# A change to a kernel

A Trainium2 kernel in raw Bass. Each change is traced through the code before it is run; then its result is given, and at the end why.

## The inputs

From the reference program:

~~~python
D_MODEL = 1024
BATCH = 1
SEQ = 512
DEPTH = 1
CONV_WIDTH = D_MODEL // 2
CONV_K = 3
GLA_HEADS = 4
GLA_DV = (D_MODEL // 2) // GLA_HEADS
GLA_DK = GLA_DV // 2
GLA_K = GLA_HEADS * GLA_DK
GLA_V = GLA_HEADS * GLA_DV
GLA_GATE_RANK = 16
GLA_TAU = 16.0
GLA_CHUNK = 64
MIX_WIDTH = CONV_WIDTH + GLA_V
IN_COLS = 3 * CONV_WIDTH + 2 * GLA_K + 2 * GLA_V + GLA_GATE_RANK
PEER_HEADS = 8
PEER_N_KEYS = 128
PEER_N_EXPERTS = PEER_N_KEYS * PEER_N_KEYS
PEER_TOPK = 16
PEER_QDIM = 256
PEER_HALF = PEER_QDIM // 2
PEER_BLOCK = 128
LN_EPS = 1e-5
RMS_EPS = 1e-6
kernel_name = "hybrid_conv_gla_peer_deepnorm_adaln"
_drawn_inputs = setup_inputs
def setup_inputs(seed: int = 0) -> dict:
    key = jax.random.key(seed)
    ks = jax.random.split(key, 20)
    beta = (8.0 * DEPTH) ** -0.25
    f32 = jnp.float32
    nrm = lambda k, shape, s: (jax.random.normal(k, shape, f32) * s)
    return {
        "x": nrm(ks[0], (BATCH, SEQ, D_MODEL), 1.0),
        "c": nrm(ks[1], (BATCH, D_MODEL), 1.0),
        "w_mod": nrm(ks[2], (D_MODEL, 6 * D_MODEL), 0.5 * D_MODEL ** -0.5),
        "b_mod": nrm(ks[3], (6 * D_MODEL,), 0.02),
        "w_in": nrm(ks[4], (D_MODEL, IN_COLS), D_MODEL ** -0.5),
        "conv_w": nrm(ks[5], (CONV_K, CONV_WIDTH), CONV_K ** -0.5),
        "gla_gate_up": nrm(ks[6], (GLA_GATE_RANK, GLA_K), GLA_GATE_RANK ** -0.5),
        "gla_gate_bias": nrm(ks[7], (GLA_K,), 0.1),
        "gla_norm_g": 1.0 + nrm(ks[8], (GLA_V,), 0.02),
        "w_out": nrm(ks[9], (MIX_WIDTH, D_MODEL), beta * MIX_WIDTH ** -0.5),
        "ln1_g": 1.0 + nrm(ks[10], (D_MODEL,), 0.02),
        "ln1_b": nrm(ks[11], (D_MODEL,), 0.02),
        "peer_wq": nrm(ks[12], (D_MODEL, PEER_HEADS * PEER_QDIM), D_MODEL ** -0.5),
        "peer_subkeys": nrm(ks[13], (PEER_HEADS, 2, PEER_N_KEYS, PEER_HALF), PEER_HALF ** -0.5),
        "peer_u": nrm(ks[14], (PEER_N_EXPERTS, D_MODEL), D_MODEL ** -0.5),
        "peer_v": nrm(ks[15], (PEER_N_EXPERTS, D_MODEL), beta),
        "ln2_g": 1.0 + nrm(ks[16], (D_MODEL,), 0.02),
        "ln2_b": nrm(ks[17], (D_MODEL,), 0.02),
    }
def setup_inputs(seed=0):
    import zlib
    import numpy as np
    out = dict(_drawn_inputs(seed))
    spreads = {}
    factors = {'gla_norm_g': 3.039, 'ln2_g': 2.868, 'ln2_b': 2.874}
    for name, (base, spread) in spreads.items():
        noise = np.random.default_rng([zlib.crc32(name.encode()), seed]).standard_normal(out[name].shape)
        drawn = base * np.exp(spread * noise) if base else spread * noise
        out[name] = __import__('jax').numpy.asarray(drawn.astype(out[name].dtype))
    for name, factor in factors.items():
        out[name] = (out[name] * factor).astype(out[name].dtype)
    return out
~~~

## The kernel

This version passes the check below. Parts that the changes do not touch are left out, as marked.

~~~python
from contextlib import ExitStack
import concourse.bass as bass
from concourse import mybir
F32 = mybir.dt.float32
U32 = mybir.dt.uint32
ALU = mybir.AluOpType
ACT = mybir.ActivationFunctionType
P = 128
LN_EPS = 1e-5
RMS_EPS = 1e-6
GLA_TAU = 16.0
CHUNK = 64
TOPK = 16
RING = 8
STEP = 4
LOWEST = -3.0e38
def build(nc, x, c, w_mod, b_mod, w_in, conv_w, gla_gate_up, gla_gate_bias, gla_norm_g, w_out,
          ln1_g, ln1_b, peer_wq, peer_subkeys, peer_u, peer_v, ln2_g, ln2_b, out):
    _, SEQ, D = x.shape
    KC = D // P
    NB = SEQ // P
    CW = conv_w.shape[1]
    CC = CW // P
    RANK, GK = gla_gate_up.shape
    GV = gla_norm_g.shape[0]
    GH = GV // P
    GP = GK // P
    DK = GK // GH
    NCH = SEQ // CHUNK
    HEADS, _, NKEYS, HALF = peer_subkeys.shape
    QD = 2 * HALF
    NG = HEADS * NB
    ALPHA = 2.0 ** 0.25
    assert NB == 4 and HALF == P and NKEYS == P
    ctx = ExitStack()
    with ctx:
        def sb(name, shape, dt=F32):
            return ctx.enter_context(nc.sbuf_tensor(name, shape, dt))
        def psum(name):
            return ctx.enter_context(nc.psum_tensor(name, [P, 1024], F32))
        def sem(name):
            return ctx.enter_context(nc.semaphore(name))
        u_ring = sb("u_ring", [P, RING, D])
        v_ring = sb("v_ring", [P, RING, D])
        x_sb = sb("x_sb", [P, NB, D])
        hT = sb("hT", [P, KC, SEQ])
        h2 = sb("h2", [P, NB, D])
        mixT = sb("mixT", [P, KC, SEQ])
        rows = sb("rows", [P, 6 * D])
# ... lines 50 to 61 stand in the diff
        modc = sb("modc", [P, 2 * KC])
        gate_up = sb("gate_up", [RANK, GK])
        w_ring = u_ring[:, :, :].rearrange("p a b -> p (a b)").rearrange("p (s k c) -> p s k c", s=4, k=KC)
        m_ring = v_ring[:, :, :].rearrange("p a b -> p (a b)").rearrange("p (s c) -> p s c", s=4)
        wout = v_ring
        h2f = h2[:, :, :].rearrange("p a b -> p (a b)")
        cgate = h2f[:, 0:CC * SEQ].rearrange("p (c t) -> p c t", c=CC)
        uconv = h2f[:, CC * SEQ:2 * CC * SEQ].rearrange("p (c t) -> p c t", c=CC)
        q_ = mid[:, 0:1024].rearrange("p (c t) -> p c t", c=GP)
        k_ = mid[:, 1024:2048].rearrange("p (c t) -> p c t", c=GP)
        v_ = mid[:, 2048:4096].rearrange("p (b e) -> p b e", b=NB)
# ... lines 73 to 88 stand in the diff
            n = 1
            for s in shape:
                n *= s
# ... lines 92 to 116 left out
        dots = small([2, TOPK])
# ... lines 118 to 120 left out
        mv = small([2])
        std = small([1])
        rstd = small([1])
# ... lines 124 to 126 left out
        lng, lnb = rows[:, 0:D], rows[:, D:2 * D]
        gate1, shift2, scale2, gate2 = (rows[:, D * i:D * (i + 1)] for i in (2, 3, 4, 5))
        pa, pb, pc, pd = psum("pa"), psum("pb"), psum("pc"), psum("pd")
        bank = [t[:, 512 * i:512 * (i + 1)] for t in (pa, pb, pc, pd) for i in range(2)]
        yps = [pa, pb]
# ... lines 132 to 137 left out
        s_lnr = sem("ln_rows_landed")
        s_ln2r = sem("ln2_rows_landed")
        s_wo = sem("w_out_landed")
        s_wq = sem("wq_landed")
        s_u = [sem(f"u_landed{i}") for i in range(RING)]
# ... lines 143 to 154 left out
        s_job = sem("projection_in_psum")
        s_ja = sem("projection_copied_by_scalar")
        s_jv = sem("projection_read_by_vector")
        s_rb = sem("mod_rows_in_psum")
        s_rbe = sem("mod_rows_ready")
        s_z = sem("gate_in_psum")
        s_gs = sem("gate_step_of_scalar")
        s_gv = sem("gate_step_of_vector")
        s_klp = sem("klT_in_psum")
        s_klt = sem("klT_ready")
        s_kv = sem("kv_in_psum")
        s_st = sem("state_ready")
        s_at = sem("scores_of_attention_in_psum")
        s_am = sem("attention_masked")
        s_o = sem("o_in_psum")
        s_sq = sem("o_squared")
        s_ms = sem("mean_square_in_psum")
# ... lines 172 to 177 stand in the diff
        s_lnz = sem("w_out_product_read")
        s_h2 = sem("h2_ready")
        s_tp = sem("h2_transposed")
        s_tpe = sem("h2T_ready")
        s_skp = sem("subkeys_transposed")
        s_ske = sem("subkeysT_ready")
# ... lines 184 to 190 left out
        s_dot = sem("dot_done")
# ... lines 192 to 195 left out
        s_yr = sem("y_read")
        s_fin = sem("result_ready")
        WT = 256
        tiles = [12, 6, 7, 8, 9, 10, 11, 2, 4, 0, 3, 5, 1]
        q_tile, k_tile, v_tile, r_tile, g_tile = 6, 7, 8, 10, 12
        jobs = []
        for n, t in enumerate(tiles):
# ... lines 203 to 210 left out
            else:
                kind = ("cb", "cc", "ch")[t // 2]
                jobs += [(n, kind, 2 * (t % 2) + i) for i in range(2)]
        by_vector = ("cb", "ch")
        read_by, counts = [], {"a": 0, "v": 0}
        for _, kind, _ in jobs:
# ... lines 217 to 222 stand in the diff
        def mod_tile(i):
            return (i, 0) if i < KC else ((i - KC) // 2, 2 * D * (1 + (i - KC) % 2))
        block = ctx.enter_context(nc.Block())
        @block.sync
        def _(sp):
            sp.dma_start(prow[0:8, :], c.rearrange("a (k p) -> (a k) p", p=P)).then_inc(s_par, 16)
            sp.dma_start(prow[8:10, :], gla_gate_bias.rearrange("(k p) -> k p", p=P)).then_inc(s_par, 16)
            sp.dma_start(prow[10:14, :], gla_norm_g.rearrange("(k p) -> k p", p=P)).then_inc(s_par, 16)
            sp.dma_start(prow[14:26, :], conv_w.rearrange("j (k p) -> (j k) p", p=P)).then_inc(s_par, 16)
# ... lines 232 to 250 left out
            sp.dma_start(gate_up[:, :], gla_gate_up).then_inc(s_wq, 16)
# ... lines 252 to 254 left out
            for n in range(4, len(tiles)):
                for _ in range(6 if n == 4 else 4):
                    if i < MT:
# ... lines 258 to 266 stand in the diff
                    sp.dma_start(lnb, ln1_b.partition_broadcast(P)).then_inc(s_lnr, 16)
# ... lines 268 to 280 stand in the diff
            sp.wait_ge(s_out, 16 * NB)
        @block.gpsimd
        def _(pool):
            nc.gpsimd.memset(rows[:, :], 0.0).then_inc(s_zero, 1)
# ... lines 285 to 291 stand in the diff
            nc.gpsimd.affine_select(out=ident[:, :], in_=ident[:, :], compare_op=ALU.not_equal, fill=1.0,
# ... lines 293 to 299 stand in the diff
                pool.indirect_dma_start(ring, None, table[:, :],
                                        bass.IndirectOffsetOnAxis(ap=idx_col, axis=0)).then_inc(landed, 16)
            def slot(h, b, g, u=True, v=True):
                first = isinstance(g, int) and g < 2
                if u:
                    pool.wait_ge(s_idx, g + 1)
                    pool.nop(nofuse=True)
                for s in range(TOPK):
                    if u and s % STEP == 0 and not (g is 0 and s < RING):
                        pool.wait_ge(s_dot, 16 * g + s + STEP - RING)
                        pool.nop(nofuse=True)
                    if u:
                        gather(u_ring[:, s % RING, :], peer_u, idx[:, b, s:s + 1], s_u[s % RING])
                    if v and s == 0 and first:
                        pool.wait_ge(s_wop, NB)
                        pool.nop(nofuse=True)
                    if v and s % STEP == 0 and not (first and s < RING):
                        pool.wait_ge(s_vu, 16 * (g - 1) + s + STEP - RING)
# ... lines 318 to 325 stand in the diff
            slot(HEADS, 0, NG, u=False)
        @block.scalar
        def _(act):
            def copy(dst, src):
                return nc.scalar.activation(dst, src, ACT.Copy)
# ... lines 331 to 333 left out
            nc.scalar.activation(siluc[:, :], pcol[:, 0:KC], ACT.Silu).then_inc(s_col, 1)
# ... lines 335 to 339 left out
            nc.scalar.activation(modc[:, KC:2 * KC], bank[7][:, KC:2 * KC], ACT.Identity, bias=1.0).then_inc(s_mce, 1)
            act.drain()
            for k in range(KC):
                nc.scalar.activation(hT[:, k, :], hT[:, k, :], ACT.Identity, bias=modc[:, k:k + 1],
                                     scale=modc[:, KC + k:KC + k + 1]).then_inc(s_h, 1)
            def mod_rows():
                for j in range(8):
                    act.wait_ge(s_rb, j + 1)
# ... lines 348 to 375 stand in the diff
                    copy(q_[:, i, :], src).then_inc(s_ja, 1)
                elif kind == "k":
                    copy(k_[:, i, :], src).then_inc(s_ja, 1)
                elif kind == "v":
                    copy(v_[:, 2 * i[1]:2 * i[1] + 2, WT * i[0]:WT * (i[0] + 1)],
                         src.rearrange("p (b e) -> p b e", b=2)).then_inc(s_ja, 1)
                elif kind == "r":
# ... lines 383 to 402 stand in the diff
            def copy_subkeys(h):
# ... lines 404 to 416 stand in the diff
            def softmax_top(g, par):
                act.wait_ge(s_top, g + 1)
# ... lines 419 to 427 stand in the diff
                nc.scalar.activation(act_[:, b % 2, :], dots[:, b % 2, :], ACT.Gelu).then_inc(s_gel, 1)
                act.wait_ge(s_coef, g + 1)
                for s in range(TOPK):
                    if not first:
                        act.wait_ge(s_vu, 16 * (g - 1) + s + 1)
                    nc.scalar.activation(diag[:, s, :], ident[:, :], ACT.Copy,
                                         scale=coef[:, b % 2, s:s + 1]).then_inc(s_diag, 1)
            def next_head(h):
# ... lines 436 to 444 stand in the diff
                    next_head(1)
            with act.Fori(1, HEADS - 1) as h:
                for b in range(NB):
# ... lines 448 to 456 left out
        def _(dve):
            dve.wait_ge(s_col, 1)
            dve.wait_ge(s_bmod, 16)
            for i in range(MT):
                k, col = mod_tile(i)
                dve.wait_ge(s_m[i % 4], 16 * (i // 4 + 1))
                acc = rows[:, col:col + 2 * D]
# ... lines 464 to 474 stand in the diff
            bch = gx1.rearrange("p (n t) -> p n t", t=CHUNK)
# ... lines 476 to 503 stand in the diff
                    nc.vector.scalar_tensor_tensor(out=y[:, back:SEQ], in0=uconv[:, i, 0:SEQ - back],
                                                   scalar=tap[2 - back], in1=y[:, back:SEQ],
                                                   op0=ALU.mult, op1=ALU.add)
# ... lines 507 to 521 stand in the diff
            def mask(hd):
                dve.wait_ge(s_at, hd + 1)
                if hd >= 2:
                    dve.wait_ge(s_o, hd - 1)
                keep = causal[:, :].bitcast(U32).unsqueeze(1).to_broadcast((P, NB, P))
                nc.vector.copy_predicated(attn[:, hd % 2], keep,
# ... lines 528 to 534 stand in the diff
                dve.drain()
                y = mixT[:, CC + hd, :]
                nc.vector.tensor_tensor(y, bank[4 + hd % 2], rms[:, hd % 2, :], ALU.mult)
# ... lines 538 to 558 stand in the diff
                nc.vector.bn_aggr(mv, stats)
                dve.drain()
                nc.vector.tensor_scalar(mv[:, 1:2], mv[:, 1:2], LN_EPS, None, ALU.add).then_inc(s_lv, 1)
# ... lines 562 to 579 stand in the diff
                nc.vector.max_index(where[:, 0:8], best_[:, 0:8], values)
                last = nc.vector.match_replace(out=rest_, in_to_replace=best_[:, 0:8], in_values=values,
                                               imm_value=LOWEST)
# ... lines 583 to 587 left out
            def select(g, b):
# ... lines 589 to 615 left out
                nc.vector.scalar_tensor_tensor(out=idx[:, b, :], in0=keys[:, :, 0], scalar=float(NKEYS),
                                               in1=keys[:, :, 1], op0=ALU.mult, op1=ALU.add).then_inc(s_idx, 1)
                dve.drain()
            def add_y(g, b, into_new):
                dve.wait_ge(s_vu, 16 * g + 16)
                y = yps[b % 2][:, :]
                if into_new:
# ... lines 623 to 659 stand in the diff
                for b in range(NB):
                    g = h * NB + b
                    slot(h, b, g)
# ... lines 663 to 673 left out
        def _(pe):
# ... lines 675 to 689 left out
            mm.then_inc(s_mc, 1)
            def mod_rows():
                pe.wait_ge(s_mu, MT)
                for j in range(8):
                    if j >= 2:
                        pe.wait_ge(s_rbe, j - 1)
                    nc.tensor.matmul(bank[6 + j % 2], ones[:, :], rows[:, 2 * D + 512 * j:2 * D + 512 * (j + 1)],
                                     start=True, stop=True).then_inc(s_rb, 1)
            def gates():
                pe.wait_ge(s_wq, 16)
# ... lines 700 to 717 stand in the diff
                    lo = 0 if kind == "glr" else P * (j - first_job[n])
# ... lines 719 to 746 stand in the diff
            def scores_of(hd):
                i, lo = hd // 2, DK * (hd % 2)
# ... lines 749 to 754 left out
                mm.then_inc(s_at, 1)
            def outputs_of(hd):
                i, lo = hd // 2, DK * (hd % 2)
                pe.wait_ge(s_am, hd + 1)
                pe.wait_ge(s_st, i + 1)
                if hd >= 2:
                    pe.wait_ge(s_mix, hd - 1)
                o = bank[4 + hd % 2]
                for b in range(NB):
                    mm = nc.tensor.matmul(o[:, b * P:(b + 1) * P], v_[:, b, hd * P:(hd + 1) * P],
                                          attn[:, hd % 2, b, :], start=True, stop=False, skip_group_check=True)
# ... lines 766 to 794 stand in the diff
                for p in range(2):
                    mm = nc.tensor.matmul(sps[b % 2][:, p, :], qT[:, p, b * P:(b + 1) * P], skT[:, p, :],
                                          start=True, stop=True)
                mm.then_inc(s_sc, 1)
            def subkeys(h):
                pe.wait_ge(s_wq, 16 * (2 * h + 3))
# ... lines 801 to 828 stand in the diff
                                              hT[:, k, b * P:(b + 1) * P], start=k == 0, stop=k == KC - 1)
                mm.then_inc(s_qp, 1)
                pe.wait_ge(s_qe, b + 1)
                scores(b, b)
            def next_head(h):
                subkeys(h)
                pe.wait_ge(s_ske, h + 1)
# ... lines 836 to 840 left out
            def weigh(g, b):
                if not (isinstance(g, int) and g < 2):
                    pe.wait_ge(s_yr, g - 1)
                for s in range(TOPK):
                    pe.wait_ge(s_diag, 16 * g + s + 1)
                    pe.wait_ge(s_v[s % RING], 16 * (2 * g + s // RING + 1))
                    for half in range(2):
                        mm = nc.tensor.matmul(yps[b % 2][:, 512 * half:512 * (half + 1)], diag[:, s, :],
# ... lines 849 to 856 stand in the diff
                if b == 2:
                    pe.wait_ge(s_qe, NB + 1)
# ... lines 859 to 894 left out
~~~

## The check

Each version is built for the chip and then run in the instruction-level simulator with its race detector on. The run must end, and the outputs must be finite and agree with the reference within bounds. A version can fail by a data race, a semaphore race, a deadlock, NaN or inf, wrong values, a read of memory that it has not written, or a refusal by the build. The simulator fills memory that was never written with NaN and refuses most reads of bytes that still belong to an earlier tile. The race detector takes semaphore waits and drains, with what follows from them, as order. Queue order serves between TensorE's matmuls and transposes, except in the row-tile case below; on another engine it does not order a compute instruction's write after an earlier compute instruction's read, whatever the distance. It also counts as data races, when nothing orders them, two engines on one PSUM bank and 32-partition quadrant, reads included; two matmuls from different row tiles of one tiling mode into one bank and quadrant; and two Pool instructions in which different Q7 cores both read or both write the same 16 partitions, the cores being counted from each operand's start partition. A wait on an engine's compute instruction covers its earlier compute instructions. Most reads of SBUF or PSUM bytes last written under another tensor's name are refused, padding included.

## Change 1, to the kernel above

~~~diff
--- before.py
+++ after.py
@@ -50,12 +50,10 @@
         mid = sb("mid", [P, 6656])
         gx = sb("gx", [P, 3 * 1024])
         wq_sb = sb("wq_sb", [P, KC, QD])
-        sk_sb = sb("sk_sb", [P, 2, HALF])
-        skT = sb("skT", [P, 2, NKEYS])
+        misc = sb("misc", [P, 2 * SEQ])
         ident = sb("ident", [P, P])
         ones = sb("ones", [P, P])
         causal = sb("causal", [P, P])
-        restart = sb("restart", [P, SEQ])
         prow = sb("prow", [32, P])
         pcol = sb("pcol", [P, 32])
         siluc = sb("siluc", [P, KC])
@@ -73,16 +71,19 @@
         r_ = mid[:, 4096:6144].rearrange("p (h t) -> p h t", h=GH)
         glr = mid[0:RANK, 6144:6656]
         gx0, gx1, gx2 = (gx[:, 1024 * i:1024 * (i + 1)] for i in range(3))
-        uf = u_ring[:, :, :].rearrange("p a b -> p (a b)")
-        klT = uf[:, 0:1024].rearrange("p (c b d) -> p c b d", c=GP, b=NB)
-        state = uf[:, 1024:1024 + GP * (NCH - 1) * P].rearrange("p (c n e) -> p c n e", c=GP, n=NCH - 1)
-        attn = uf[:, 3072:4096].rearrange("p (i b t) -> p i b t", i=2, b=NB)
-        sq = uf[:, 4096:5120].rearrange("p (i t) -> p i t", i=2)
-        rms = uf[:, 5120:6144].rearrange("p (i t) -> p i t", i=2)
+        restart = misc[:, SEQ:2 * SEQ]
+        attn = misc[:, :].rearrange("p (i b t) -> p i b t", i=2, b=NB)
+        wqf = wq_sb[:, :, :].rearrange("p k c -> p (k c)")
+        klT = wqf[:, 0:1024].rearrange("p (c b d) -> p c b d", c=GP, b=NB)
+        state = [wqf[:, o:o + (NCH - 1) * P].rearrange("p (n e) -> p n e", e=P) for o in (1024, 0)]
+        sq = gx1.rearrange("p (i t) -> p i t", i=2)
+        rms = gx2.rearrange("p (i t) -> p i t", i=2)
         diag = mid[:, 0:2048].rearrange("p (s t) -> p s t", s=TOPK)
         ln_t = mid[:, 2048:3072]
-        ln_o = mid[:, 3072:4096]
+        fold_tmp = mixT[:, KC - 2:KC, :].rearrange("p k t -> p (k t)")
         qT = mid[:, 4096:5120].rearrange("p (a t) -> p a t", a=2)
+        sk_sb = misc[:, 0:2 * HALF].rearrange("p (a n) -> p a n", a=2)
+        skT = misc[:, 2 * HALF:4 * HALF].rearrange("p (a n) -> p a n", a=2)
         yacc = mixT[:, :, :].rearrange("p a b -> p (a b)").rearrange("p (b d) -> p b d", b=NB)
         at = [0]
         def small(shape, dt=F32):
@@ -172,6 +173,9 @@
         s_msv = sem("mean_square_read")
         s_rt = sem("rms_root_ready")
         s_mix = sem("mix_ready")
+        s_wg = sem("w_out_rows_gated")
+        s_fold = sem("h2_rows_folded")
+        s_x1 = sem("x1_ready")
         s_wop = sem("w_out_product_in_psum")
         s_lv = sem("ln_variance_ready")
         s_ls = sem("ln_std_ready")
@@ -217,6 +221,9 @@
             e = "v" if kind in by_vector else "a"
             counts[e] += 1
             read_by.append((e, counts[e]))
+        n_attn = sum(kind not in ("cb", "cc", "ch") for _, kind, _ in jobs)
+        job_bank = [j % 4 if j < n_attn else (j - n_attn) % 2 for j in range(len(jobs))]
+        before = [max((m for m in range(j) if job_bank[m] == job_bank[j]), default=None) for j in range(len(jobs))]
         first_job = [min(j for j, job in enumerate(jobs) if job[0] == n) for n in range(len(tiles))]
         last_job = [max(j for j, job in enumerate(jobs) if job[0] == n) for n in range(len(tiles))]
         MT = 3 * KC
@@ -258,9 +265,6 @@
                         load_mod(i)
                         i += 1
                 load_win(n)
-                if n == 5:
-                    sp.dma_start(wq_sb[:, :, :], peer_wq[:, 0:QD].rearrange("(k p) c -> p k c", p=P)).then_inc(s_wq, 16)
-                    sp.dma_start(sk_sb[:, :, :], peer_subkeys[0].rearrange("a n d -> n a d")).then_inc(s_wq, 16)
                 if n == 7:
                     sp.wait_ge(s_mce, 1)
                     sp.dma_start(lng, ln1_g.partition_broadcast(P)).then_inc(s_lnr, 16)
@@ -268,13 +272,16 @@
                 if n == 9:
                     sp.wait_ge(s_mu, MT)
                     sp.dma_start(wout[:, :, :], w_out.rearrange("(k p) n -> p k n", p=P)).then_inc(s_wo, 16)
-            sp.wait_ge(s_h2, NB)
+            sp.wait_ge(s_o, GH)
+            sp.dma_start(wq_sb[:, :, :], peer_wq[:, 0:QD].rearrange("(k p) c -> p k c", p=P)).then_inc(s_wq, 16)
+            sp.dma_start(sk_sb, peer_subkeys[0].rearrange("a n d -> n a d")).then_inc(s_wq, 16)
+            sp.wait_ge(s_x1, NB)
             sp.dma_start(lng, ln2_g.partition_broadcast(P)).then_inc(s_ln2r, 16)
             sp.dma_start(lnb, ln2_b.partition_broadcast(P)).then_inc(s_ln2r, 16)
             with sp.Fori(1, HEADS) as h:
                 sp.wait_ge(s_qp, NB + h - 1)
                 sp.dma_start(wq_sb[:, :, :], peer_wq[:, bass.ds(h * QD, QD)].rearrange("(k p) c -> p k c", p=P)).then_inc(s_wq, 16)
-                sp.dma_start(sk_sb[:, :, :], peer_subkeys[bass.ds(h, 1)].rearrange("o a n d -> n (o a) d")).then_inc(s_wq, 16)
+                sp.dma_start(sk_sb, peer_subkeys[bass.ds(h, 1)].rearrange("o a n d -> n (o a) d")).then_inc(s_wq, 16)
             for b in range(NB):
                 sp.wait_ge(s_fin, b + 1)
                 sp.dma_start(out[0, b * P:(b + 1) * P, :], x_sb[:, b, :]).then_inc(s_out, 16)
@@ -285,7 +292,7 @@
             nc.gpsimd.memset(ident[:, :], 0.0)
             nc.gpsimd.memset(ones[:, :], 1.0)
             nc.gpsimd.memset(causal[:, :], 1.0)
-            nc.gpsimd.memset(restart[:, :], 1.0)
+            nc.gpsimd.memset(restart, 1.0)
             nc.gpsimd.iota(seq16[:, :], [[1, TOPK]], base=0, channel_multiplier=0,
                            allow_small_or_imprecise_dtypes=True)
             pool.drain()
@@ -293,7 +300,7 @@
                                     base=0, pattern=[[-1, P]], channel_multiplier=1)
             nc.gpsimd.affine_select(out=causal[:, :], in_=causal[:, :], compare_op=ALU.is_ge, fill=0.0,
                                     base=0, pattern=[[1, P]], channel_multiplier=-1)
-            nc.gpsimd.memset(restart[:, :].rearrange("p (n t) -> p n t", t=CHUNK)[:, :, 0:1], 0.0)
+            nc.gpsimd.memset(restart.rearrange("p (n t) -> p n t", t=CHUNK)[:, :, 0:1], 0.0)
             pool.drain()
             nc.gpsimd.memset(causal[0:CHUNK, CHUNK:P], 0.0).then_inc(s_const, 1)
             def gather(ring, table, idx_col, landed):
@@ -318,8 +325,30 @@
                         pool.nop(nofuse=True)
                     if v:
                         gather(v_ring[:, s % RING, :], peer_v, idx[:, (b - 1) % NB, s:s + 1], s_v[s % RING])
+            def times(dst, a, b):
+                return nc.gpsimd.tensor_tensor(dst, a, b, ALU.mult)
+            def plus(dst, a, b):
+                return nc.gpsimd.tensor_tensor(dst, a, b, ALU.add)
+            pool.wait_ge(s_rbe, 8)
+            pool.wait_ge(s_lnr, 32)
+            times(fold_tmp, lnb, scale2)
+            pool.drain()
+            plus(shift2, shift2, fold_tmp)
+            times(scale2, scale2, lng).then_inc(s_fold, 1)
+            pool.wait_ge(s_wo, 16)
+            for k in range(KC):
+                times(wout[:, k, :], wout[:, k, :], gate1).then_inc(s_wg, 1)
+            def x1(b):
+                pool.wait_ge(s_h2, b + 1)
+                times(x_sb[:, b, :], x_sb[:, b, :], lng)
+                pool.drain()
+                plus(x_sb[:, b, :], x_sb[:, b, :], lnb).then_inc(s_x1, 1)
+            x1(0)
+            x1(1)
             for b in range(NB):
                 slot(0, b, b, v=b > 0)
+                if b < 2:
+                    x1(b + 2)
             with pool.Fori(1, HEADS) as h:
                 for b in range(NB):
                     slot(h, b, h * NB + b)
@@ -348,28 +377,27 @@
                     plus = 0.0 if j // 2 == 1 else 1.0
                     nc.scalar.activation(rows[:, 2 * D + 512 * j:2 * D + 512 * (j + 1)], bank[6 + j % 2],
                                          ACT.Identity, bias=plus).then_inc(s_rbe, 1)
-            def gate_chain():
+            def gate_logs():
                 zz = gx0.rearrange("p (c t) -> p c t", c=GP)
                 for i in range(GP):
                     act.wait_ge(s_z, i + 1)
-                    nc.scalar.activation(zz[:, i, :], bank[4 + i], ACT.Identity,
-                                         bias=pcol[:, 8 + i:9 + i]).then_inc(s_gs, 1)
+                    nc.scalar.activation(zz[:, i, :], bank[4 + i], ACT.Identity, bias=pcol[:, 8 + i:9 + i])
                 act.drain()
                 nc.scalar.activation(gx1, gx0, ACT.Abs)
                 act.drain()
                 nc.scalar.activation(gx1, gx1, ACT.Exp, scale=-1.0)
                 act.drain()
                 nc.scalar.activation(gx1, gx1, ACT.Ln, bias=1.0).then_inc(s_gs, 1)
+            def gate_exps():
                 act.wait_ge(s_gv, 1)
                 nc.scalar.activation(gx0, gx1, ACT.Exp, scale=1.0 / GLA_TAU).then_inc(s_gs, 1)
                 act.wait_ge(s_gv, 2)
                 nc.scalar.activation(gx2, gx2, ACT.Exp, scale=1.0 / GLA_TAU).then_inc(s_gs, 1)
                 nc.scalar.activation(gx1, gx1, ACT.Exp, scale=-1.0 / GLA_TAU).then_inc(s_gs, 1)
-            for j, (n, kind, i) in enumerate(jobs):
-                if kind in by_vector:
-                    continue
+            def copy_job(j):
+                _, kind, i = jobs[j]
                 act.wait_ge(s_job, j + 1)
-                src = bank[j % 4]
+                src = bank[job_bank[j]]
                 if kind == "glr":
                     copy(glr, src[0:RANK, :]).then_inc(s_ja, 1)
                 elif kind == "q":
@@ -383,20 +411,34 @@
                     nc.scalar.activation(r_[:, i, :], src, ACT.Silu).then_inc(s_ja, 1)
                 else:
                     copy(cgate[:, i, :], src).then_inc(s_ja, 1)
-                if kind == "r" and i == 3:
-                    mod_rows()
-                    gate_chain()
+            def square(hd):
+                act.wait_ge(s_o, hd + 1)
+                nc.scalar.activation(sq[:, hd % 2, :], bank[4 + hd % 2], ACT.Square).then_inc(s_sq, 1)
+            def root(hd):
+                act.wait_ge(s_msv, hd + 1)
+                nc.scalar.activation(rms[:, hd % 2, :], rms[:, hd % 2, :], ACT.Sqrt).then_inc(s_rt, 1)
+            for j in range(n_attn):
+                copy_job(j)
+                if j == 2:
+                    gate_logs()
+            gate_exps()
+            mod_rows()
+            conv = n_attn
+            copy_job(conv)
             for i in range(GP):
                 act.wait_ge(s_klp, i + 1)
                 copy(klT[:, i].rearrange("p b d -> p (b d)"), bank[4 + i]).then_inc(s_klt, 1)
-            for hd in range(GH):
-                act.wait_ge(s_o, hd + 1)
-                nc.scalar.activation(sq[:, hd % 2, :], bank[4 + hd % 2], ACT.Square).then_inc(s_sq, 1)
-                if hd >= 1:
-                    act.wait_ge(s_msv, hd)
-                    nc.scalar.activation(rms[:, (hd - 1) % 2, :], rms[:, (hd - 1) % 2, :], ACT.Sqrt).then_inc(s_rt, 1)
-            act.wait_ge(s_msv, GH)
-            nc.scalar.activation(rms[:, (GH - 1) % 2, :], rms[:, (GH - 1) % 2, :], ACT.Sqrt).then_inc(s_rt, 1)
+            copy_job(conv + 1)
+            square(0)
+            square(1)
+            root(0)
+            root(1)
+            square(2)
+            copy_job(conv + 6)
+            root(2)
+            square(3)
+            copy_job(conv + 7)
+            root(3)
             def ln_root(n):
                 act.wait_ge(s_lv, n)
                 nc.scalar.activation(std, mv[:, 1:2], ACT.Sqrt).then_inc(s_ls, 1)
@@ -404,13 +446,9 @@
                 act.wait_ge(s_skp, h + 1)
                 copy(skT[:, :, :].rearrange("p a n -> p (a n)"), pc[:, 0:2 * NKEYS]).then_inc(s_ske, 1)
             def front(b):
-                ln_root(b + 1)
-                if b == 0:
-                    copy_subkeys(0)
-                for half in range(2):
-                    act.wait_ge(s_tp, 2 * b + half + 1)
-                    copy(hT[:, 4 * half:4 * half + 4, b * P:(b + 1) * P],
-                         bank[4 + half].rearrange("p (k t) -> p k t", k=4)).then_inc(s_tpe, 1)
+                act.wait_ge(s_tp, b + 1)
+                copy(hT[:, :, b * P:(b + 1) * P],
+                     pc[:, :].rearrange("p (k t) -> p k t", k=KC)).then_inc(s_tpe, 1)
                 act.wait_ge(s_qp, b + 1)
                 copy(qT[:, :, b * P:(b + 1) * P],
                      pc[:, :].rearrange("p (a t) -> p a t", a=2)[:, :, 0:P]).then_inc(s_qe, 1)
@@ -419,9 +457,13 @@
                 nc.scalar.activation(expo[:, par, :], top[:, par, :], ACT.Exp, bias=ntop[:, par, :],
                                      accum_out=esum[:, par, :]).then_inc(s_exp, 1)
             def slot(h, b, g, more=True, first=False):
+                if first:
+                    ln_root(3)
+                    front(1)
                 if more:
                     softmax_top(g + 1, (b + 1) % 2)
                 if first:
+                    ln_root(4)
                     front(2)
                     front(3)
                 act.wait_ge(s_dot, 16 * g + 16)
@@ -436,9 +478,11 @@
                 copy_subkeys(h)
                 act.wait_ge(s_qp, NB + h)
                 copy(qT[:, :, :].rearrange("p a t -> p (a t)"), pc[:, :]).then_inc(s_qe, 1)
+            ln_root(1)
+            copy_subkeys(0)
+            ln_root(2)
             front(0)
             softmax_top(0, 0)
-            front(1)
             for b in range(NB):
                 slot(0, b, b, first=b == 0)
                 if b == 1:
@@ -464,11 +508,11 @@
                 nc.vector.scalar_tensor_tensor(out=acc, in0=m_ring[:, i % 4, :], scalar=siluc[:, k:k + 1],
                                                in1=acc, op0=ALU.mult, op1=ALU.add).then_inc(s_mu, 1)
                 dve.drain()
-            dve.wait_ge(s_gs, GP + 1)
+            dve.wait_ge(s_gs, 1)
             nc.vector.scalar_tensor_tensor(out=gx0, in0=gx0, scalar=0.0, in1=gx1, op0=ALU.min, op1=ALU.subtract)
             dve.drain()
             for i in range(GP):
-                last = nc.vector.tensor_tensor_scan(gx1[:, SEQ * i:SEQ * (i + 1)], restart[:, :],
+                last = nc.vector.tensor_tensor_scan(gx1[:, SEQ * i:SEQ * (i + 1)], restart,
                                                     gx0[:, SEQ * i:SEQ * (i + 1)], 0.0, ALU.mult, ALU.add)
             last.then_inc(s_gv, 1)
             dve.drain()
@@ -476,28 +520,28 @@
             nc.vector.tensor_tensor(gx2.rearrange("p (n t) -> p n t", t=CHUNK),
                                     bch[:, :, CHUNK - 1:CHUNK].to_broadcast((P, GP * NCH, CHUNK)),
                                     bch, ALU.subtract).then_inc(s_gv, 1)
-            dve.wait_ge(s_gs, GP + 2)
+            nc.vector.memset(attn.rearrange("p i b t -> p (i b t)"), 0.0)
+            dve.wait_ge(s_gs, 2)
             qf, kf = mid[:, 0:1024], mid[:, 1024:2048]
             nc.vector.scalar_tensor_tensor(out=qf, in0=qf, scalar=float(DK) ** -0.5, in1=gx0,
                                            op0=ALU.mult, op1=ALU.mult)
-            dve.wait_ge(s_gs, GP + 3)
+            dve.wait_ge(s_gs, 3)
             nc.vector.tensor_tensor(gx2, kf, gx2, ALU.mult).then_inc(s_gv, 1)
-            dve.wait_ge(s_gs, GP + 4)
+            dve.wait_ge(s_gs, 4)
             dve.drain()
             nc.vector.tensor_tensor(kf, kf, gx1, ALU.mult).then_inc(s_gv, 1)
-            for j, (n, kind, i) in enumerate(jobs):
-                if kind not in by_vector:
-                    continue
+            def conv_job(j):
+                _, kind, i = jobs[j]
                 dve.wait_ge(s_job, j + 1)
-                src = bank[j % 4]
+                src = bank[job_bank[j]]
                 if kind == "ch":
                     at_cc = next(m for m, job in enumerate(jobs) if job[1:] == ("cc", i))
                     dve.wait_ge(s_ja, read_by[at_cc][1])
                     nc.vector.tensor_tensor(uconv[:, i, :], src, cgate[:, i, :], ALU.mult).then_inc(s_jv, 1)
-                    dve.drain()
-                    continue
+                    return
                 y = mixT[:, i, :]
                 tap = [pcol[:, 14 + CC * t + i:15 + CC * t + i] for t in range(3)]
+                dve.drain()
                 nc.vector.tensor_scalar(y, uconv[:, i, :], tap[2], None, ALU.mult)
                 dve.drain()
                 for back in (1, 2):
@@ -507,15 +551,14 @@
                     dve.drain()
                 nc.vector.tensor_tensor(y, y, src, ALU.mult).then_inc(s_jv, 1)
             ebt = gx0.rearrange("p (c t) -> p c t", c=GP)
-            nc.vector.memset(attn.rearrange("p i b t -> p (i b t)"), 0.0)
-            for i in range(GP):
+            def states(i):
                 dve.wait_ge(s_kv, i + 1)
-                kv = (pa, pb)[i][:, :].rearrange("p (o n e) -> p n o e", o=2, e=P)
-                nc.vector.tensor_copy(state[:, i, 0, :], kv[:, 0, 0, :])
+                kv = pb[:, :].rearrange("p (o n e) -> p n o e", o=2, e=P)
+                nc.vector.tensor_copy(state[i][:, 0, :], kv[:, 0, 0, :])
                 dve.drain()
                 for n in range(1, NCH - 1):
                     last = nc.vector.scalar_tensor_tensor(
-                        out=state[:, i, n, :], in0=state[:, i, n - 1, :],
+                        out=state[i][:, n, :], in0=state[i][:, n - 1, :],
                         scalar=ebt[:, i, CHUNK * n + CHUNK - 1:CHUNK * (n + 1)], in1=kv[:, n // 2, n % 2, :],
                         op0=ALU.mult, op1=ALU.add)
                     dve.drain() if n < NCH - 2 else last.then_inc(s_st, 1)
@@ -528,7 +571,7 @@
                                           bank[6 + hd % 2].rearrange("p (b t) -> p b t", b=NB)).then_inc(s_am, 1)
             def normalise(hd):
                 dve.wait_ge(s_ms, hd + 1)
-                nc.vector.tensor_scalar(rms[:, hd % 2, :], bank[hd % 2], 1.0 / P, RMS_EPS,
+                nc.vector.tensor_scalar(rms[:, hd % 2, :], bank[2 + hd % 2], 1.0 / P, RMS_EPS,
                                         ALU.mult, ALU.add).then_inc(s_msv, 1)
                 dve.wait_ge(s_rt, hd + 1)
                 nc.vector.reciprocal(rms[:, hd % 2, :], rms[:, hd % 2, :])
@@ -538,21 +581,25 @@
                 dve.drain()
                 nc.vector.scalar_tensor_tensor(out=y, in0=y, scalar=pcol[:, 10 + hd:11 + hd], in1=r_[:, hd, :],
                                                op0=ALU.mult, op1=ALU.mult).then_inc(s_mix, 1)
-            dve.drain()
+            conv = n_attn
+            states(0)
+            conv_job(conv + 2)
+            states(1)
             mask(0)
             mask(1)
+            conv_job(conv + 3)
             mask(2)
+            conv_job(conv + 4)
+            mask(3)
             normalise(0)
-            mask(3)
-            for hd in range(1, GH):
-                normalise(hd)
-            def layer_norm(n, y, gate, res, dst, y_read=None):
-                first = nc.vector.tensor_tensor(ln_t, y, gate, ALU.mult)
-                if y_read is not None:
-                    first.then_inc(y_read, 1)
-                dve.drain()
-                nc.vector.scalar_tensor_tensor(out=ln_t, in0=res, scalar=ALPHA, in1=ln_t, op0=ALU.mult, op1=ALU.add)
-                dve.drain()
+            conv_job(conv + 5)
+            normalise(1)
+            dve.wait_ge(s_fold, 1)
+            normalise(2)
+            normalise(3)
+            for j in range(conv + 8, conv + 12):
+                conv_job(j)
+            def standardise(n, dst):
                 for i in range(2):
                     nc.vector.bn_stats(stats[:, i, :], ln_t[:, 512 * i:512 * (i + 1)])
                 dve.drain()
@@ -562,18 +609,17 @@
                 dve.wait_ge(s_ls, n)
                 nc.vector.reciprocal(rstd, std)
                 dve.drain()
-                nc.vector.tensor_scalar(ln_t, ln_t, mv[:, 0:1], rstd, ALU.subtract, ALU.mult)
-                dve.drain()
-                nc.vector.tensor_tensor(ln_t, ln_t, lng, ALU.mult)
-                dve.drain()
-                return nc.vector.tensor_tensor(dst, ln_t, lnb, ALU.add)
+                nc.vector.tensor_scalar(dst, ln_t, mv[:, 0:1], rstd, ALU.subtract, ALU.mult)
+                dve.drain()
             def front(b):
                 dve.wait_ge(s_wop, b + 1)
-                layer_norm(b + 1, pc[:, :], gate1, x_sb[:, b, :], x_sb[:, b, :], y_read=s_lnz)
-                dve.drain()
-                nc.vector.tensor_tensor(ln_o, x_sb[:, b, :], scale2, ALU.mult)
-                dve.drain()
-                nc.vector.tensor_tensor(h2[:, b, :], ln_o, shift2, ALU.add).then_inc(s_h2, 1)
+                nc.vector.scalar_tensor_tensor(out=ln_t, in0=x_sb[:, b, :], scalar=ALPHA, in1=yps[b % 2][:, :],
+                                               op0=ALU.mult, op1=ALU.add).then_inc(s_lnz, 1)
+                dve.drain()
+                standardise(b + 1, x_sb[:, b, :])
+                nc.vector.tensor_tensor(h2[:, b, :], x_sb[:, b, :], scale2, ALU.mult)
+                dve.drain()
+                nc.vector.tensor_tensor(h2[:, b, :], h2[:, b, :], shift2, ALU.add).then_inc(s_h2, 1)
             def top16(values, best_, where, rest_):
                 nc.vector.max(best_[:, 0:8], values)
                 dve.drain()
@@ -623,37 +669,52 @@
                     nc.vector.tensor_copy(yacc[:, b, :], y).then_inc(s_yr, 1)
                 else:
                     nc.vector.tensor_tensor(yacc[:, b, :], yacc[:, b, :], y, ALU.add).then_inc(s_yr, 1)
-            def slot(h, b, g, more=True, first=False):
-                if more:
-                    select(g + 1, (b + 1) % NB)
-                if first:
-                    front(2)
-                    front(3)
-                for s in range(TOPK):
-                    dve.wait_ge(s_u[s % RING], 16 * (2 * g + s // RING + 1))
-                    row = u_ring[:, s % RING, :]
-                    nc.vector.tensor_tensor_reduce(out=row, in0=row, in1=h2[:, b, :], scale=1.0, scalar=0.0,
-                                                   op0=ALU.mult, op1=ALU.add,
-                                                   accum_out=dots[:, b % 2, s:s + 1]).then_inc(s_dot, 1)
+            def dot(b, g, s):
+                dve.wait_ge(s_u[s % RING], 16 * (2 * g + s // RING + 1))
+                row = u_ring[:, s % RING, :]
+                nc.vector.tensor_tensor_reduce(out=row, in0=row, in1=h2[:, b, :], scale=1.0, scalar=0.0,
+                                               op0=ALU.mult, op1=ALU.add,
+                                               accum_out=dots[:, b % 2, s:s + 1]).then_inc(s_dot, 1)
+            def weights(b, g):
                 dve.wait_ge(s_exp, g + 1)
                 nc.vector.reciprocal(rsum, esum[:, b % 2, :])
                 dve.drain()
                 dve.wait_ge(s_gel, g + 1)
                 nc.vector.scalar_tensor_tensor(out=coef[:, b % 2, :], in0=act_[:, b % 2, :], scalar=rsum,
                                                in1=expo[:, b % 2, :], op0=ALU.mult, op1=ALU.mult).then_inc(s_coef, 1)
+            def slot(h, b, g, more=True):
+                if more:
+                    select(g + 1, (b + 1) % NB)
+                for s in range(TOPK):
+                    dot(b, g, s)
+                weights(b, g)
             def finish(b):
-                dve.drain()
-                layer_norm(NB + b + 1, yacc[:, b, :], gate2, x_sb[:, b, :], x_sb[:, b, :]).then_inc(s_fin, 1)
-            dve.wait_ge(s_lnr, 32)
-            dve.wait_ge(s_rbe, 8)
+                dve.wait_ge(s_x1, b + 1)
+                dve.drain()
+                nc.vector.tensor_tensor(ln_t, yacc[:, b, :], gate2, ALU.mult)
+                dve.drain()
+                nc.vector.scalar_tensor_tensor(out=ln_t, in0=x_sb[:, b, :], scalar=ALPHA, in1=ln_t,
+                                               op0=ALU.mult, op1=ALU.add)
+                dve.drain()
+                standardise(NB + b + 1, ln_t)
+                nc.vector.tensor_tensor(ln_t, ln_t, lng, ALU.mult)
+                dve.drain()
+                nc.vector.tensor_tensor(x_sb[:, b, :], ln_t, lnb, ALU.add).then_inc(s_fin, 1)
             front(0)
+            front(1)
             dve.drain()
             select(0, 0)
-            front(1)
-            for b in range(NB):
-                slot(0, b, b, first=b == 0)
-                if b > 0:
-                    add_y(b - 1, b - 1, True)
+            front(2)
+            for s in range(RING):
+                dot(0, 0, s)
+            select(1, 1)
+            front(3)
+            for s in range(RING, TOPK):
+                dot(0, 0, s)
+            weights(0, 0)
+            for b in range(1, NB):
+                slot(0, b, b)
+                add_y(b - 1, b - 1, True)
             nc.vector.memset(yacc[:, NB - 1, :], 0.0)
             dve.drain()
             with dve.Fori(1, HEADS - 1) as h:
@@ -700,18 +761,19 @@
                 for i in range(GP):
                     nc.tensor.matmul(bank[4 + i], gate_up[:, i * P:(i + 1) * P], glr, start=True,
                                      stop=True).then_inc(s_z, 1)
-            for j, (n, kind, i) in enumerate(jobs):
+            def project(j):
+                n, kind, i = jobs[j]
                 if j == first_job[n]:
                     pe.wait_ge(s_w[n % 4], 16 * (n // 4 + 1))
-                if j >= 4:
-                    e, count = read_by[j - 4]
+                if before[j] is not None:
+                    e, count = read_by[before[j]]
                     pe.wait_ge(s_ja if e == "a" else s_jv, count)
-                w = w_ring[:, n % 4]
+                w, to = w_ring[:, n % 4], bank[job_bank[j]]
                 if kind == "v":
                     for bb in range(2):
                         b = 2 * i[1] + bb
                         for k in range(KC):
-                            mm = nc.tensor.matmul(bank[j % 4][:, WT * bb:WT * (bb + 1)], hT[:, k, b * P:(b + 1) * P],
+                            mm = nc.tensor.matmul(to[:, WT * bb:WT * (bb + 1)], hT[:, k, b * P:(b + 1) * P],
                                                   w[:, k, :], start=k == 0, stop=k == KC - 1)
                 else:
                     m = RANK if kind == "glr" else P
@@ -719,28 +781,31 @@
                     for k in range(KC):
                         if j == 0:
                             pe.wait_ge(s_h, k + 1)
-                        mm = nc.tensor.matmul(bank[j % 4][0:m, :], w[:, k, lo:lo + m], hT[:, k, :],
+                        mm = nc.tensor.matmul(to[0:m, :], w[:, k, lo:lo + m], hT[:, k, :],
                                               start=k == 0, stop=k == KC - 1)
                 mm.then_inc(s_job, 1)
-                if kind == "r" and i == 3:
-                    mod_rows()
-                    gates()
-            pe.wait_ge(s_gv, 3)
-            kl = gx2.rearrange("p (c t) -> p c t", c=GP)
-            for i in range(GP):
-                for b in range(NB):
-                    mm = nc.tensor.transpose(bank[4 + i][:, b * P:(b + 1) * P], kl[:, i, b * P:(b + 1) * P],
-                                             ident[:, :])
-                mm.then_inc(s_klp, 1)
-            pe.wait_ge(s_jv, counts["v"])
-            for i in range(GP):
+            def turn_keys():
+                pe.wait_ge(s_gv, 3)
+                kl = gx2.rearrange("p (c t) -> p c t", c=GP)
+                for i in range(GP):
+                    for b in range(NB):
+                        mm = nc.tensor.transpose(bank[4 + i][:, b * P:(b + 1) * P], kl[:, i, b * P:(b + 1) * P],
+                                                 ident[:, :])
+                    mm.then_inc(s_klp, 1)
+            def chunk_kv(i):
                 pe.wait_ge(s_klt, i + 1)
+                if i == 0:
+                    for j in range(n_attn):
+                        if job_bank[j] in (2, 3) and j + 4 >= n_attn:
+                            pe.wait_ge(s_ja, read_by[j][1])
+                else:
+                    pe.wait_ge(s_st, i)
                 for n in range(NCH - 1):
                     lo = CHUNK * (n % 2)
                     for hh in range(2):
                         hd = 2 * i + hh
                         col = 512 * (n % 2) + P * (n // 2)
-                        mm = nc.tensor.matmul((pa, pb)[i][DK * hh:DK * (hh + 1), col:col + P],
+                        mm = nc.tensor.matmul(pb[DK * hh:DK * (hh + 1), col:col + P],
                                               klT[lo:lo + CHUNK, i, n // 2, DK * hh:DK * (hh + 1)],
                                               v_[lo:lo + CHUNK, n // 2, hd * P:(hd + 1) * P], start=True, stop=True)
                 mm.then_inc(s_kv, 1)
@@ -766,29 +831,50 @@
                     for n in (2 * b, 2 * b + 1):
                         if n == 0:
                             continue
-                        mm = nc.tensor.matmul(o[:, n * CHUNK:(n + 1) * CHUNK], state[lo:lo + DK, i, n - 1, :],
+                        mm = nc.tensor.matmul(o[:, n * CHUNK:(n + 1) * CHUNK], state[i][lo:lo + DK, n - 1, :],
                                               q_[lo:lo + DK, i, n * CHUNK:(n + 1) * CHUNK],
                                               start=False, stop=n % 2 == 1, skip_group_check=True)
                 mm.then_inc(s_o, 1)
             def mean_square(hd):
                 pe.wait_ge(s_sq, hd + 1)
-                if hd >= 2:
+                if hd < 2:
+                    pe.wait_ge(s_st, GP)
+                else:
                     pe.wait_ge(s_msv, hd - 1)
-                nc.tensor.matmul(bank[hd % 2], ones[:, :], sq[:, hd % 2, :], start=True, stop=True).then_inc(s_ms, 1)
+                nc.tensor.matmul(bank[2 + hd % 2], ones[:, :], sq[:, hd % 2, :], start=True, stop=True).then_inc(s_ms, 1)
+            for j in range(n_attn):
+                project(j)
+                if j == 2:
+                    gates()
+            mod_rows()
+            conv = n_attn
+            project(conv)
+            turn_keys()
+            project(conv + 1)
+            chunk_kv(0)
+            project(conv + 2)
+            chunk_kv(1)
             pe.wait_ge(s_gv, 4)
             pe.wait_ge(s_rbe, 8)
             scores_of(0)
             scores_of(1)
+            project(conv + 3)
             outputs_of(0)
             scores_of(2)
+            project(conv + 4)
             outputs_of(1)
             mean_square(0)
             scores_of(3)
+            project(conv + 5)
             mean_square(1)
             outputs_of(2)
+            project(conv + 6)
             mean_square(2)
             outputs_of(3)
+            project(conv + 7)
             mean_square(3)
+            for j in range(conv + 8, conv + 12):
+                project(j)
             def scores(g, b):
                 if not (isinstance(g, int) and g < 2):
                     pe.wait_ge(s_scr, g - 1)
@@ -801,28 +887,29 @@
                 for p in range(2):
                     mm = nc.tensor.transpose(pc[:, NKEYS * p:NKEYS * (p + 1)], sk_sb[:, p, :], ident[:, :])
                 mm.then_inc(s_skp, 1)
+            def mix(b):
+                if b >= 2:
+                    pe.wait_ge(s_lnz, b - 1)
+                for half in range(2):
+                    for n, k in enumerate([*range(CC, KC), *range(CC)]):
+                        if b == 0 and half == 0 and n == 0:
+                            pe.wait_ge(s_mix, GH)
+                            pe.wait_ge(s_jv, counts["v"] - 2)
+                        if b == 0 and half == 0 and n == KC - 2:
+                            pe.wait_ge(s_jv, counts["v"])
+                        if b == 0 and half == 0:
+                            pe.wait_ge(s_wg, k + 1)
+                        mm = nc.tensor.matmul(yps[b % 2][:, 512 * half:512 * (half + 1)], mixT[:, k, b * P:(b + 1) * P],
+                                              wout[:, k, 512 * half:512 * (half + 1)], start=n == 0, stop=n == KC - 1)
+                mm.then_inc(s_wop, 1)
             def front(b):
-                if b == 0:
-                    pe.wait_ge(s_wo, 16)
-                    pe.wait_ge(s_mix, GH)
-                else:
+                pe.wait_ge(s_h2, b + 1)
+                if b > 0:
                     pe.wait_ge(s_qe, b)
-                for half in range(2):
-                    for k in range(KC):
-                        mm = nc.tensor.matmul(pc[:, 512 * half:512 * (half + 1)], mixT[:, k, b * P:(b + 1) * P],
-                                              wout[:, k, 512 * half:512 * (half + 1)], start=k == 0, stop=k == KC - 1)
-                mm.then_inc(s_wop, 1)
-                pe.wait_ge(s_lnz, b + 1)
-                if b == 0:
-                    subkeys(0)
-                    pe.wait_ge(s_ske, 1)
-                pe.wait_ge(s_h2, b + 1)
-                for half in range(2):
-                    for k in range(4):
-                        mm = nc.tensor.transpose(bank[4 + half][:, k * P:(k + 1) * P],
-                                                 h2[:, b, (4 * half + k) * P:(4 * half + k + 1) * P], ident[:, :])
-                    mm.then_inc(s_tp, 1)
-                pe.wait_ge(s_tpe, 2 * b + 2)
+                for k in range(KC):
+                    mm = nc.tensor.transpose(pc[:, k * P:(k + 1) * P], h2[:, b, k * P:(k + 1) * P], ident[:, :])
+                mm.then_inc(s_tp, 1)
+                pe.wait_ge(s_tpe, b + 1)
                 for p in range(2):
                     for k in range(KC):
                         mm = nc.tensor.matmul(pc[:, 512 * p:512 * p + P], wq_sb[:, k, p * P:(p + 1) * P],
@@ -849,8 +936,14 @@
                                               v_ring[:, s % RING, 512 * half:512 * (half + 1)],
                                               start=s == 0, stop=s == TOPK - 1)
                     mm.then_inc(s_vu, 1)
+            mix(0)
+            subkeys(0)
+            mix(1)
+            pe.wait_ge(s_ske, 1)
             front(0)
+            mix(2)
             front(1)
+            mix(3)
             front(2)
             front(3)
             for b in range(1, NB):
~~~

### Trace

1. Hunks in order.
 - Buffers: `misc` replaces `sk_sb`, `skT` and `restart`. `attn` moves to `misc`, `klT`/`state` to `wq_sb`, `sq`/`rms` to `gx1`/`gx2`, and `fold_tmp` is `mixT` rows 6 and 7.
 - Semaphores: `s_wg`, `s_fold`, `s_x1` are new.
 - Projections: `job_bank` gives attention jobs `j % 4` and conv jobs banks 0/1; `before` names the previous user.
 - SP: the `wq_sb`/`sk_sb` loads move behind `s_o`, and the ln2 rows behind `s_x1`.
 - Pool: restart memsets renamed; fold, wout gating and `x1` added.
 - Scalar: gate chain split, copies interleaved with squares and roots, `front` and `ln_root` reordered.
 - Vector: `s_gs` counts changed, conv jobs interleaved, LN split, first slot opened out.
 - PE: `project`, `turn_keys`, `chunk_kv` (pb), mean squares in banks 2/3, `mix` into `yps`, `front` through pc.

2. Aliases in `misc`. Does the attn memset hit `restart` while a scan reads it? `dve.drain()` follows the scans, and the memset comes later on the same engine. `sk_sb` covers columns 0:256 and is loaded after `sp.wait_ge(s_o, GH)`, when all PE reads of `attn` are done. `skT` is written after `s_skp`, later still. All views carry one tensor name.

3. Aliases in `wq_sb`. `klT` is 0:1024, `state[0]` 1024:1920, `state[1]` 0:896. `states(1)` writes over `klT` only after `s_kv` reaches 2, which sits on the last matmul of `chunk_kv(1)` and covers both reads of `klT`. The weight load waits for `s_o` 4, after every state read. No overlap in time.

4. `sq`, `rms`, `fold_tmp`. `gx1`'s last old reader is the Vector multiply carrying `s_gv` 4, awaited by PE before any scores, so `square(0)` is later. `gx2` is read by `turn_keys`, whose completion reaches Vector through `s_klp`, `s_klt` and `s_kv`. `fold_tmp` overlaps the outputs of heads 2 and 3; `dve.wait_ge(s_fold, 1)` stands before `normalise(2)`, and the increment is behind the Pool add that reads it.

5. Fold arithmetic. x1 = z·lng + lnb, so h2 = z·(lng·scale2) + (lnb·scale2 + shift2). Pool forms the product, drains, adds to `shift2`, then scales `scale2`. This is the same function. Operands are SBUF, all from partition 0, so the Q7 shares match.

6. Gate semaphores. Increments now are Ln → 1, then three Exps → 2, 3, 4; Vector waits 1, 2, 3, 4. Act issues `gate_exps` after all attention copies, so `s_gs` 2 also covers the q and k copies that Vector scales. These counts agree.

7. Job numbering. The attention jobs come first, then tiles 2, 4, 0, 3, 5, 1 give, from `conv`: cc0, cc1, ch0, ch1, cb0, cb1, cc2, cc3, ch2, ch3, cb2, cb3. The offsets are 0 to 11. Vector reads offsets 2, 3, 4, 5, 8, 9, 10, 11, so `s_jv` becomes 1 to 8 and `counts["v"]` is 8. Scalar reads offsets 0, 1, 6, 7 in that order. Banks are offset % 2: offset 10 (cb2) is in bank 0, offset 11 (cb3) in bank 1.

8. Bank reuse between projections. Offset 2 waits on offset 0's `s_ja`, offset 4 on `s_jv` 1, offset 6 on `s_jv` 3. Offset 10 waits on offset 8 (`s_jv` 5), and offset 11 on offset 9 (`s_jv` 6). Every project-to-project reuse is guarded. For pb, `chunk_kv(0)` waits for the last readers of banks 2 and 3, `chunk_kv(1)` for `s_st` 1, and mean squares for `s_st` 2. Chunks with lo 0 go to bank 2 and lo 64 to bank 3, so row tiles keep separate banks.

9. What guards pa when `mix(0)` follows the last projections? The order on PE is `project(conv+10)`, `project(conv+11)`, then `mix(0)`. Its first matmul is half 0, k = 4, into `yps[0][:, 0:512]`. With `yps = [pa, pb]` that is bank 0. Waits before it: `b >= 2` is false, so no `s_lnz`; `s_mix` ≥ 4; `pe.wait_ge(s_jv, counts["v"] - 2)`, i.e. 6; and `s_wg` ≥ 5.
   `s_jv` 6 is offset 9, ch3. Bank 0 at that moment holds cb2 from offset 10, whose reader is `nc.vector.tensor_tensor(y, y, src, ALU.mult).then_inc(s_jv, 1)`, which makes 7. The wait for 8 comes only at `n == KC - 2`, after six matmuls of half 0 have gone into bank 0. It protects `mixT` rows 2 and 3, not the bank.

10. Can another wait close it? `s_mix` 4 comes from `normalise(3)`, issued by Vector before offsets 8 to 11. `s_wg` comes from Pool, which depends on `s_rbe`, `s_lnr`, `s_wo`, none tied to `s_jv` 7. `project(conv+11)` needs `s_jv` 6 only. So no path leads from Vector's read of bank 0 to the `start=True` matmul. The cb job also runs a tensor_scalar and two taps with drains before reading `src`. The Trainium skill's PSUM page says hardware does not arbitrate TensorE against VectorE on one bank and quadrant. Half 1 into bank 1 follows the wait for 8, so that bank is safe.

11. Remaining places, briefly. `mix(1)` into pb follows `s_mix` 4, hence all `s_msv` reads. `mix(2)` and `mix(3)` wait for `s_lnz` 1 and 2. For circular waiting: Vector's eight first dots need Pool's slot 0, which needs `s_h2` 2 and `s_idx` 1, both earlier on Vector. Act's `ln_root(3)` needs `front(2)` on Vector, fed by PE `mix(2)` after `front(0)`. Pool's gather 8 needs `s_dot` 4 and gather 12 needs 8, both met before `select(1, 1)`. `mix(3)` waits for nothing later than `front(1)`. No cycle shows in the printed lines; the inside of `select` is left out.

12. Weighing. Aliases, counts and queue order hold, but `mix(0)` overwrites bank 0 with nothing ordering it after Vector's read of the cb2 projection. The missing order exists on every schedule; wrong values in `mixT` row 2 would be a later consequence. The forecast is a data race reported on PSUM bank 0.

Verdict before the run: it fails with a data race (chance of passing: 4 in 100).

### Result

The version failed with a data race.

~~~text
RaceCondition: Single-core race (core 0)
READ(mid) without proper synchronization with prior op WRITE(mid) which is Activation instruction #21, but this READ is only synchronized with Activation instructions through #20.
Prior Instruction I-1213 : ACT Activation wait:S[projection_in_psum]>=1 out=[dt.float32@mid_set+6144:[[6656, 16], [1, 512]]] in=[dt.float32@pa_set:[[1024, 16], [1, 512]], 0, 1, 0] func=ActivationFunctionType.Copy  update:S[projection_copied_by_scalar]++1
Current Instruction I-3475 :  PE Matmult wait:S[wq_landed]>=16 out=[dt.float32@pc_set:[[1024, 128], [1, 512]]] in=[dt.float32@mid_set+6144:[[6656, 16], [1, 512]], dt.float32@gate_up_set:[[256, 16], [1, 128]]] start_tensor_calc=True stop_tensor_calc=True tile_size=(32, 128) tile_position=(0, 0)  update:S[gate_in_psum]++1
  Fil
~~~

## Trying a fix

The matmul into `pc` reads `glr`, 16 rows at `mid+6144`, which ACT #21 writes by `copy(glr, ...)`; PE is synchronized with ACT only through #20. The call `if j == 2: gates()` set it off: `before` is None for jobs 0 to 3, so no `s_ja` wait precedes it. In the old order, waits for later projections covered that copy. The message is cut after "Fil". The repair must make `gates` wait for job 0's count, 1, and leave its early place alone. The same slip, a wait lost by a move, stands in `mix(0)`, as steps 9 and 10 found: `counts["v"] - 2` is 6, ch3, while bank 0's last reader, cb2, makes `s_jv` 7. Minus 1 supplies it; the later wait for 8 still guards bank 1 and the last rows.

~~~diff
--- before.py
+++ after.py
@@ -758,4 +758,5 @@
                                      start=True, stop=True).then_inc(s_rb, 1)
             def gates():
+                pe.wait_ge(s_ja, read_by[0][1])
                 pe.wait_ge(s_wq, 16)
                 for i in range(GP):
@@ -895,5 +896,5 @@
                         if b == 0 and half == 0 and n == 0:
                             pe.wait_ge(s_mix, GH)
-                            pe.wait_ge(s_jv, counts["v"] - 2)
+                            pe.wait_ge(s_jv, counts["v"] - 1)
                         if b == 0 and half == 0 and n == KC - 2:
                             pe.wait_ge(s_jv, counts["v"])
~~~

`s_ja` 1 sits on the `glr` copy, which needs only `s_job` 1, issued before `gates`; no cycle arises. `s_jv` 7 sits on Vector's last read of bank 0, whose projection precedes `mix(0)` on PE, so that wait can be met too. No buffer or increment changes. The remaining risk is a further fault behind the first, in the new aliases or in left-out lines such as `select`; the printed orders recount cleanly. Chance of passing: 82 in 100.

The patched version passed the check.

The pass confirms that the `gates` wait removes the reported race. The `counts["v"] - 1` wait closes a gap seen in the code that no run tested alone. Neither version was run on a chip. The patch cures the fault. `gates` stays early; it gives up only overlap with the `glr` copy, and in `mix(0)` with cb2's read. The first wait could equally stand at the `if j == 2` call.

## Why change 1 failed

The deciding rule is the message's: a cross-engine read needs a wait that covers the write. The Trainium skill's architecture page agrees that engines meet only through semaphores. Before the change, `gates()` followed the last `r` job, and job 4's wait on `read_by[j - 4]` already covered the copy. A chip is exposed too: PE could read `glr` before the copy lands. Jobs 1 and 2 give the copy some time but no guarantee; not run.

The trace in hindsight. The data race forecast was right, but its cause was not the reported one.

Steps 9 and 10 decided it, on `mix(0)` and bank 0. By the printed lines that is a second real fault, not run alone; the patched version waits there for `s_jv` 7.

Step 12 is false: "a data race reported on PSUM bank 0"; the report names SBUF `mid`. Step 6 checked the `s_gs` counts and Vector's operands but never asked what orders PE's read of `glr`; step 8 listed only bank waits. Step 11 named the omitted inside of `select`.

To carry over. When a consumer block moves earlier in an engine's loop, list the waits it used to inherit from the iterations now behind it, and check that each operand's writer on another engine is still covered by a wait.
